# A change to a kernel

A Trainium2 kernel in Tile. Each change is traced through the code before it is run; then its result is given, and at the end why.

## The inputs

From the reference program:

~~~python
D_MODEL = 1024
BATCH = 1
SEQ = 512
DEPTH = 2
GRID_W = 64
CTX_LEN = 256
HEAD_DIM = 64
NA_HEADS = 8
NA_WIDTH = NA_HEADS * HEAD_DIM
WIN_R = 8
WIN_C = 16
GQA_Q_HEADS = 8
GQA_KV_HEADS = 2
GQA_GROUP = GQA_Q_HEADS // GQA_KV_HEADS
GQA_WIDTH = GQA_Q_HEADS * HEAD_DIM
GQA_KV_WIDTH = GQA_KV_HEADS * HEAD_DIM
Q_BLOCK = 128
ROPE_THETA = 10000.0
ROT_AXIS = HEAD_DIM // 2
EPS = 1e-6
SPLIT_SIZES = (NA_WIDTH, NA_WIDTH, GQA_KV_WIDTH, GQA_KV_WIDTH,
               NA_WIDTH, GQA_WIDTH, NA_WIDTH, GQA_WIDTH, D_MODEL, D_MODEL)
KV_COLS = 2 * NA_WIDTH + 2 * GQA_KV_WIDTH
IN_COLS = sum(SPLIT_SIZES)
kernel_name = "hybrid_na_gqa_prefix_dit"
_drawn_inputs = setup_inputs
def setup_inputs(seed: int = 0) -> dict:
    key = jax.random.key(seed)
    ks = jax.random.split(key, 16)
    f32 = jnp.float32
    nrm = lambda k, shape, s: jax.random.normal(k, shape, f32) * s
    return {
        "x": nrm(ks[0], (BATCH, SEQ, D_MODEL), 1.0),
        "c": nrm(ks[1], (BATCH, D_MODEL), 1.0),
        "ctx": nrm(ks[2], (BATCH, CTX_LEN, D_MODEL), 1.0),
        "c_ctx": nrm(ks[3], (D_MODEL,), 1.0),
        "w_ada": nrm(ks[4], (DEPTH, D_MODEL, 3 * D_MODEL), D_MODEL ** -0.5),
        "b_ada": nrm(ks[5], (DEPTH, 3 * D_MODEL), 0.02),
        "norm_g": 1.0 + nrm(ks[6], (DEPTH, D_MODEL), 0.05),
        "w_in": nrm(ks[7], (DEPTH, D_MODEL, IN_COLS), D_MODEL ** -0.5),
        "q_norm_a": 1.0 + nrm(ks[8], (DEPTH, HEAD_DIM), 0.05),
        "k_norm_a": 1.0 + nrm(ks[9], (DEPTH, HEAD_DIM), 0.05),
        "q_norm_b": 1.0 + nrm(ks[10], (DEPTH, HEAD_DIM), 0.05),
        "k_norm_b": 1.0 + nrm(ks[11], (DEPTH, HEAD_DIM), 0.05),
        "rpb": nrm(ks[12], (DEPTH, NA_HEADS, 2 * WIN_R - 1, 2 * WIN_C - 1), 0.1),
        "w_o_a": nrm(ks[13], (DEPTH, NA_WIDTH, D_MODEL), NA_WIDTH ** -0.5),
        "w_o_b": nrm(ks[14], (DEPTH, GQA_WIDTH, D_MODEL), GQA_WIDTH ** -0.5),
        "w_out": nrm(ks[15], (DEPTH, D_MODEL, D_MODEL), D_MODEL ** -0.5),
    }
def setup_inputs(seed=0):
    import zlib
    import numpy as np
    out = dict(_drawn_inputs(seed))
    spreads = {}
    factors = {'b_ada': 3.645,
     'norm_g': 3.98,
     'q_norm_a': 8.0,
     'k_norm_a': 8.0,
     'q_norm_b': 8.0,
     'k_norm_b': 8.0,
     'rpb': 8.0}
    for name, (base, spread) in spreads.items():
        noise = np.random.default_rng([zlib.crc32(name.encode()), seed]).standard_normal(out[name].shape)
        drawn = base * np.exp(spread * noise) if base else spread * noise
        out[name] = __import__('jax').numpy.asarray(drawn.astype(out[name].dtype))
    for name, factor in factors.items():
        out[name] = (out[name] * factor).astype(out[name].dtype)
    return out
~~~

## The kernel

This version passes the check below. Parts that the changes do not touch are left out, as marked.

~~~python
from contextlib import ExitStack
import concourse.bass as bass
import concourse.tile as tile
from concourse import mybir
from concourse._compat import with_exitstack
F32 = mybir.dt.float32
F32R = mybir.dt.float32r
AF = mybir.ActivationFunctionType
ALU = mybir.AluOpType
AX = mybir.AxisListType.X
DM = 1024
NLAT = 512
NCTX = 256
NTOK = NLAT + NCTX
HD = 64
GRID_W = 64
ROWS = 8
KT = DM // 128
EPS = 1e-6
NEG = -1.0e30
# ... lines 21 to 27 stand in the diff
    return ap.bitcast(F32R)
def F(ap):
    return ap.bitcast(F32)
@with_exitstack
def hybrid_kernel(es: ExitStack, tc, x, ctx, cvec, w_ada, b_ada, small, gvec, w_in, w_o_a, w_o_b, w_out,
                  bias_int, bias_edge, rope, ident_d, out):
    nc = tc.nc
    V, S, G, T = nc.vector, nc.scalar, nc.gpsimd, nc.tensor
    cp = es.enter_context(tc.tile_pool(name="cp", bufs=1))
    bigp = es.enter_context(tc.tile_pool(name="bigp", bufs=9))
    wp = es.enter_context(tc.tile_pool(name="wp", bufs=8))
    sp = es.enter_context(tc.tile_pool(name="sp", bufs=3))
    drp = es.enter_context(tc.tile_pool(name="drp", bufs=1, space=bass.MemoryType.DRAM))
    uid = [0]
    def nm(s):
        uid[0] += 1
        return f"{s}_{uid[0]}"
    def big(name):
        return bigp.tile([128, 3072], F32, tag="big", name=nm(name))
# ... lines 47 to 52 left out
        for kind, (bufs, cols) in kinds.items():
            pool = tc.tile_pool(name=nm("ps" + kind), bufs=bufs, space=bass.MemoryType.PSUM)
            pm[kind] = (pm["es"].enter_context(pool), cols)
    def psw(n=512, kind="w"):
        pool, cols = pm[kind]
        return pool.tile([128, cols], F32, tag=kind, name=nm("ps" + kind))[:, :n]
# ... lines 59 to 68 left out
    ident = cp.tile([128, 128], F32, name="ident")
    nc.sync.dma_start(ident, ident_d)
# ... lines 71 to 76 left out
    gbc = cp.tile([128, 4, 64], F32, name="gbc")
    hx0 = [[big("hx") for _ in range(2)] for _ in range(2)]
    yT = [big("yT") for _ in range(2)]
# ... lines 80 to 86 left out
    G.memset(ehalf, -0.5)
    ones = cp.tile([128, 128], F32, name="ones")
    G.memset(ones, 1.0)
    cth = stp.tile([16, 128], F32, name="cth")
    S.activation(cth, crow, AF.Tanh, scale=0.5)
    csl = stp.tile([16, 128], F32, name="csl")
    V.scalar_tensor_tensor(csl, cth, 1.0, crow, ALU.add, ALU.mult)
    V.tensor_scalar(csl, csl, 0.5, None, ALU.mult)
    scol = cp.tile([128, 8, 2], F32, name="scol")
    pt = psw(16, "t")
    T.transpose(pt, csl, ident[0:16, 0:16])
# ... lines 98 to 100 left out
    V.tensor_tensor(sc4[:, :, 2:4], scol, F(sc4[:, :, 0:2]), ALU.subtract)
    gcol = cp.tile([128, 52], F32, name="gcol")
    pt = psw(52, "t")
    T.transpose(pt, stg, ident[0:52, 0:52])
# ... lines 105 to 108 left out
    def mod_finish(l, sums, k0, k1):
        for v in range(2):
            sh, sc = modc[:, l, v, k0:k1], modc[:, l, v, 8 + k0:8 + k1]
            V.tensor_tensor(sh, sums[:, 0, :, v], gcol[:, 16 * l + k0:16 * l + k1], ALU.add)
            V.tensor_tensor(sc, sums[:, 1, :, v], gcol[:, 16 * l + 8 + k0:16 * l + 8 + k1], ALU.add)
            V.tensor_scalar(sc, sc, 1.0, 32.0, ALU.add, ALU.mult)
            V.tensor_tensor(sc, sc, gcol[:, 32 + 8 * l + k0:32 + 8 * l + k1], ALU.mult)
    def ada_half(half, pool):
        row = pool.tile([4, 2, 512], F32, tag="row", name=nm("row"), bufs=1)
        for part in range(2):
            pt = psw()
            c0 = 1024 * part + 512 * half
            for k in range(KT):
                w = pool.tile([128, 512], F32, tag="rawx", name=nm("rawx"), bufs=8)
                nc.sync.dma_start(w, w_ada[0, 128 * k:128 * k + 128, c0:c0 + 512])
                hi = wp.tile([128, 512], F32R, tag="whi", name=nm("whi"))
                S.copy(hi, w)
                lo = wp.tile([128, 512], F32R, tag="wlo", name=nm("wlo"))
                (G if k % 3 == 2 else V).tensor_tensor(lo, w, F(hi), ALU.subtract)
                T.matmul(pt[0:4], sc4[:, k, :], hi, start=k == 0, stop=False)
                T.matmul(pt[0:4], sc4[:, k, :], lo, start=False, stop=k == KT - 1)
            S.copy(row[:, part, :], pt[0:4])
        pt = psw(32, "t")
        for part in range(2):
            for f in range(4):
                T.transpose(pt[:, 16 * part + 4 * f:16 * part + 4 * f + 4],
                            row[:, part, 128 * f:128 * f + 128], ident[0:4, 0:4])
# ... lines 136 to 138 left out
        V.tensor_tensor(sums, sums, pv[:, :, :, 2:4], ALU.add)
        mod_finish(0, sums, 4 * half, 4 * half + 4)
    def ada_steps(l, col0, nv, pool, done):
        st = {}
        def step(k):
            if k == 0:
                st["a"] = [pool.tile([128, 512], F32, tag=f"acc{v}", name=nm("acc"), bufs=1) for v in range(nv)]
# ... lines 146 to 155 left out
    def ada_cols(l, pool):
        sums = cp.tile([128, 2, 8, 2], F32, name=nm("sums"), tag="sums")
        res = []
        for ch in range(4):
            def done(accs, ch=ch):
                pt = psw(8, "t")
                for v in range(2):
                    for f in range(4):
                        T.matmul(pt[:, 2 * f + v:2 * f + v + 1], accs[v][:, 128 * f:128 * f + 128],
# ... lines 165 to 171 left out
    def ada_gate(l, pool, nv):
        gv = pool.tile([128, nv, DM], F32, tag="gate", name=nm("gate"), bufs=1)
        brow = pool.tile([128, DM], F32, tag="brow", name=nm("brow"), bufs=1)
        nc.sync.dma_start(brow, b_ada[l:l + 1, 2048:3072].to_broadcast([128, DM]))
        res = []
        for ch in range(2):
            def done(accs, ch=ch):
                for v in range(nv):
                    pt = psw(512, "t")
                    T.matmul(pt, ones, accs[v], start=True, stop=True)
                    g = gv[:, v, 512 * ch:512 * ch + 512]
                    V.tensor_tensor(g, pt, brow[:, 512 * ch:512 * ch + 512], ALU.add)
                    V.tensor_scalar(g, g, 0.5, None, ALU.mult)
            res += ada_steps(l, 2048 + 512 * ch, nv, pool, done)
        return gv, res
    def rstd(ss, n, eps_n, w):
        a = sp.tile([128, 8], F32, tag="rsa", name=nm("rsa"))
        G.tensor_scalar(a[:, :w], ss, eps_n, None, ALU.add)
        b = sp.tile([128, 8], F32, tag="rsb", name=nm("rsb"))
        G.tensor_tensor(b[:, :w], a[:, :w], ehalf[:, :w], ALU.pow)
        return b[:, :w]
    def make_hx(l, t, xt, hx, pool):
        full = pool.tile([128, 8, 128], F32, tag="full", name=nm("full"), bufs=2)
        ss = sp.tile([128, 1], F32, tag="ss1", name=nm("ss1"))
        S.activation(full.rearrange("p a b -> p (a b)"), xt, AF.Square, accum_out=ss)
        rs = rstd(ss, 1, DM * EPS, 1)
        y = pool.tile([128, DM], F32, tag="y", name=nm("y"), bufs=1)
        V.tensor_scalar(y, xt, rs, None, ALU.mult)
        v = 0 if t < 4 else 1
        full = pool.tile([128, 8, 128], F32, tag="full", name=nm("full"), bufs=2)
        for h in range(2):
            pt = psw(512, "t")
            for k in range(4):
                T.transpose(pt[:, 128 * k:128 * k + 128], y[:, 512 * h + 128 * k:512 * h + 128 * k + 128], ident)
            for k in range(4):
                kk = 4 * h + k
                S.activation(full[:, kk, :], pt[:, 128 * k:128 * k + 128], AF.Identity,
                             bias=modc[:, l, v, kk:kk + 1], scale=modc[:, l, v, 8 + kk:9 + kk])
            hi = hx[0][h].rearrange("p (k n) -> p k n", k=4)[:, :, 128 * t:128 * t + 128]
            lo = hx[1][h].rearrange("p (k n) -> p k n", k=4)[:, :, 128 * t:128 * t + 128]
            V.tensor_copy(R(hi), full[:, 4 * h:4 * h + 4, :])
            V.tensor_tensor(R(lo), full[:, 4 * h:4 * h + 4, :], hi, ALU.subtract)
    def start_y(t, pool, yT):
        xt = xts0[t]
        junk = pool.tile([128, DM], F32, tag="junk", name=nm("junk"), bufs=1)
        ss = sp.tile([128, 1], F32, tag="ss1", name=nm("ss1"))
        S.activation(junk, xt, AF.Square, accum_out=ss)
        rs = rstd(ss, 1, DM * EPS, 1)
        V.tensor_scalar(xt, xt, rs, None, ALU.mult)
        for h in range(2):
            pt = psw(512, "t")
            for k in range(4):
                T.transpose(pt[:, 128 * k:128 * k + 128], xt[:, 512 * h + 128 * k:512 * h + 128 * k + 128], ident)
            d = yT[h].rearrange("p (k n) -> p k n", k=4)[:, :, 128 * t:128 * t + 128]
            (S.copy if h else V.tensor_copy)(d, pt.rearrange("p (k n) -> p k n", k=4))
    def start_mod(k, yT, hx):
        d = yT[k // 4].rearrange("p (k n) -> p k n", k=4)[:, k % 4, :]
        for v, (n0, n1) in enumerate(((0, 512), (512, 768))):
            V.tensor_scalar(d[:, n0:n1], d[:, n0:n1], modc[:, 0, v, 8 + k:9 + k], modc[:, 0, v, k:k + 1],
                            ALU.mult, ALU.add)
        hi, lo = hx_k(hx, 0, k), hx_k(hx, 1, k)
        S.copy(R(hi), d)
        (G if k % 3 == 2 else V).tensor_tensor(R(lo), d, hi, ALU.subtract)
    def load_w(src, col0, n, nk, lo_eng, k0=0):
        res = []
        for k in range(k0, k0 + nk):
            raw = raw_tile()
            nc.sync.dma_start(raw[:, :n], src[128 * k:128 * k + 128, col0:col0 + n])
            hi = wp.tile([128, 512], F32R, tag="whi", name=nm("whi"))
            S.copy(hi[:, :n], raw[:, :n])
            lo = wp.tile([128, 512], F32R, tag="wlo", name=nm("wlo"))
            e = lo_eng(k)
            e.tensor_tensor(lo[:, :n], raw[:, :n], F(hi[:, :n]), ALU.subtract)
            res.append((hi, lo))
        return res
    pool_lo = lambda k: G
    mix_lo = lambda k: V if k % 2 == 1 else G
    def hx_k(hx, part, k):
        return hx[part][k // 4].rearrange("p (k n) -> p k n", k=4)[:, k % 4, :]
    def mm3(ps, lhs, rhs, first, last):
        T.matmul(ps, lhs[0], rhs[0], start=first, stop=False)
        T.matmul(ps, lhs[0], rhs[1], start=False, stop=False)
        T.matmul(ps, lhs[1], rhs[0], start=False, stop=last)
    def tok_mm(ps, w, n, a, t, k0, k1):
        for k in range(k0, k1):
            hi, lo = a(0, k), a(1, k)
            mm3(ps, (R(hi[:, 128 * t:128 * t + 128]), R(lo[:, 128 * t:128 * t + 128])),
                (w[k][0][:, :n], w[k][1][:, :n]), k == 0, k == KT - 1)
    def tok_proj(w, n, a, t, evac):
        ps = psw(n)
        tok_mm(ps, w, n, a, t, 0, KT)
        evac(t, ps)
    def chan_proj(w, f, a, n0, n1, evac):
        ps = psw(n1 - n0)
        nk = len(w)
        for k in range(nk):
            hi, lo = a(0, k), a(1, k)
            mm3(ps, (w[k][0][:, 128 * f:128 * f + 128], w[k][1][:, 128 * f:128 * f + 128]),
                (R(hi[:, n0:n1]), R(lo[:, n0:n1])), k == 0, k == nk - 1)
        evac(f, n0, n1, ps)
    hp = {}
    def run(fill, n):
        for _ in range(min(n, len(fill))):
            fill.pop(0)()
    def head_rstd(ps, nh):
        sq = hp["p"].tile([128, 512], F32, tag="sq", name=nm("sq"), bufs=2)
        S.activation(sq[:, :64 * nh], ps, AF.Square)
        ss = sp.tile([128, 8], F32, tag="ss8", name=nm("ss8"))
        V.tensor_reduce(ss[:, :nh], sq[:, :64 * nh].rearrange("p (h d) -> p h d", d=64), AX, ALU.add)
        return rstd(ss[:, :nh], nh, HD * EPS, nh)
    def mul_heads(dst, ps, rs, nh):
# ... lines 283 to 292 stand in the diff
        V.tensor_tensor(R(lo), ps, hi, ALU.subtract)
    def evac_va(dsts):
        def f(t, ps):
            d = dsts[t // 3].rearrange("p (t n) -> p t n", t=3)[:, t % 3, :]
            d = d.rearrange("p (r q d) -> p r q d", q=4, d=64)
            s = ps.rearrange("p (r e d) -> p r e d", e=2, d=64)
# ... lines 299 to 316 stand in the diff
        qt = 6 if first else 4
        a_hx = lambda part, k: hx_k(hx, part, k)
        spans = [(0, 512), (512, 768)] if first else [(0, 512)]
        W = w_in[l]
        gq = gcol[:, 48 + 2 * l:49 + 2 * l]
# ... lines 322 to 328 stand in the diff
            for t in range(5):
                pss.append(psw())
                tok_mm(pss[t], w, 512, a_hx, t, 0, 4)
# ... lines 332 to 338 stand in the diff
            tok_proj(w, 512, a_hx, 5, ev)
            bg = ada_cols(1, hp["p"])
        else:
# ... lines 342 to 348 stand in the diff
        gk8 = cp.tile([128, 64], F32, name="gk8", tag="gk8")
        G.tensor_scalar(gk8, gbc[:, 2 * l + 1, :], 8.0, None, ALU.mult)
        grow = (gbc[:, 2 * l, :], gk8)
        with tc.tile_pool(name=f"rot{l}", bufs=1) as rp:
            cosn = rp.tile([128, 2, 4, 64], F32, name=nm("cosn"))
            nc.sync.dma_start(cosn, rope)
            for i in range(2):
                for j in range(2):
                    G.tensor_tensor(tabs[:, i, j], cosn[:, j],
                                    grow[i].unsqueeze(1).to_broadcast([128, 4, 64]), ALU.mult)
        va = [big("va0"), big("va1")]
        w = load_w(W, C_AV, 512, KT, mix_lo)
# ... lines 361 to 383 stand in the diff
                        res.append(lambda f=f, n0=n0, n1=n1: chan_proj(st["w"], f, a_hx, n0, n1, evac))
                return res
            def g_pieces(col0, dst):
                st = {}
                def evac(f, n0, n1, ps):
                    d = dst.rearrange("p (f n) -> p f n", f=4)[:, f, n0:n1]
                    S.activation(d, ps, AF.Tanh, scale=0.5)
                def ld():
                    st["w"] = load_w(W, col0, 512, KT, pool_lo)
                res = [ld]
                for f in range(4):
                    for n0, n1 in spans:
                        res.append(lambda f=f, n0=n0, n1=n1: chan_proj(st["w"], f, a_hx, n0, n1, evac))
                return res
            def softmax_tail(p, n, r, pieces, eng=None):
                V.reciprocal(r, r)
                for i, (c0, c1) in enumerate(pieces):
                    if eng is None:
                        V.tensor_scalar(p[:, c0:c1], p[:, c0:c1], r[:, i:i + 1], 0.5, ALU.mult, ALU.mult)
                    else:
                        G.tensor_scalar(r[:, i:i + 1], r[:, i:i + 1], 0.5, None, ALU.mult)
                        G.tensor_tensor(p[:, c0:c1], p[:, c0:c1],
                                        r[:, i:i + 1].to_broadcast([128, c1 - c0]), ALU.mult)
            def transpose_split(blocks, n0=0, n1=512):
                pt = psw(512, "t")
                for src, c0 in blocks:
                    if c0 is None:
                        T.transpose(pt.rearrange("p (s n) -> p s n", n=64)[:, 0:8:7, :], src, ident)
                    else:
                        T.transpose(pt[:, c0:c0 + 128], src, ident)
                hi = att["p"].tile([128, 512], F32R, tag="pth", name=nm("pth"))
                lo = att["p"].tile([128, 512], F32R, tag="ptl", name=nm("ptl"))
                S.copy(hi[:, n0:n1], pt[:, n0:n1])
                V.tensor_tensor(lo[:, n0:n1], pt[:, n0:n1], F(hi[:, n0:n1]), ALU.subtract)
                return hi, lo
            def head_out(po, e, dst):
                n = dst.shape[-1]
                m, o = 64 * e, 64 * (1 - e)
                t1 = att["p"].tile([128, 512], F32, tag="ho", name=nm("ho"), bufs=1)
# ... lines 423 to 465 stand in the diff
                    T.matmul(ps[:, c0:c0 + n], q, sl(kl), start=False, stop=True)
            def cut(a, b):
                return lambda k: k[:, a:b]
            def ctx_scores(q, kh, kl):
                pss = ps_score()
# ... lines 471 to 480 stand in the diff
                softmax_tail(p, 512, r, [(0, 256), (256, 512)])
                return p
            def ctx_values(p, vsl, dst, e):
                hi, lo = transpose_split(
                    [(p[:, 256 * i + 128 * k:256 * i + 128 * k + 128], 256 * k + 128 * i)
                     for k in range(2) for i in range(2)])
                po = psw(256, "v")
                for k in range(2):
                    T.matmul(po, vsl(4 + k), hi[:, 256 * k:256 * k + 256], start=k == 0, stop=False)
                    T.matmul(po, vsl(4 + k), lo[:, 256 * k:256 * k + 256], start=False, stop=k == 1)
                head_out(po, e, dst)
            def p_tile():
                return att["p"].tile([128, att["w"]], F32, tag="p", name=nm("p"), bufs=att["np"])
            def ps_score(n=512):
                return psw(n, "s")
            def open_att(name, width, n_p):
                st = ExitStack()
                att["p"] = st.enter_context(tc.tile_pool(name=name, bufs=2))
                att["w"], att["np"] = width, n_p
                return st
            open_ps(w=(2, 512), t=(2, 512), s=(3, 512), v=(1, 512))
            na_es = open_att(f"na{l}", 512, NP_NA)
            za = big("za")
            fill = z_pieces(C_AZ, za)
            bint = att["p"].tile([128, 512], F32, tag="bint", name=nm("bint"), bufs=1)
            bedg = att["p"].tile([128, 512], F32, tag="bedg", name=nm("bedg"), bufs=1)
            V.memset(bint[:, 256:512], 0.0)
            V.memset(bedg[:, 256:512], 0.0)
            V.memset(bedg[0:64, 128:256], NEG)
            V.memset(bedg[64:128, 0:128], NEG)
            def load_bias(h):
                nc.sync.dma_start(bint[:, 0:256], bias_int[l, h])
# ... lines 513 to 536 stand in the diff
                for i in range(4):
                    pss = ps_score()
                    qi = q[:, 128 * i:128 * i + 128]
                    if i == 0:
                        scores(pss, qi, kh, kl, [(0, 128, cut(0, 128)), (128, 384, cut(384, 768))])
                    else:
                        o = 128 * (i - 1)
                        step = 512 - o
                        def sl(k, o=o, step=step):
                            a = k[:, o:o + 256]
                            return bass.AP(tensor=a.tensor, offset=a.offset,
                                           ap=[a.ap[0], [step, 2], [1, 256]])
# ... lines 549 to 558 stand in the diff
                    ps_.append(p)
                return ps_
            def na_values(h, ps_):
                pe, p0, p1, p2 = ps_
                e = h % 2
                def vsl(t):
                    d = va[t // 3].rearrange("p (t n) -> p t n", t=3)[:, t % 3, :]
                    return R(d[:, 128 * h:128 * h + 128])
                po = psw(512, "v")
                for k in range(2):
                    c0 = 256 + 128 * k
                    hi, lo = transpose_split(
                        [(pe[:, c0:c0 + 128], None)]
                        + [(pp[:, c0:c0 + 128], 64 + 128 * i) for i, pp in enumerate((p0, p1, p2))])
                    T.matmul(po, vsl(4 + k), hi, start=k == 0, stop=False)
                    T.matmul(po, vsl(4 + k), lo, start=False, stop=False)
                hi, lo = transpose_split([(pe[:, 0:128], None), (p0[:, 0:128], 64), (p0[:, 128:256], 192),
                                          (p1[:, 0:128], 320)], 0, 448)
                for a in (hi, lo):
                    T.matmul(po[:, 0:192], vsl(0), a[:, 0:192], start=False, stop=False)
                    T.matmul(po[:, 64:320], vsl(1), a[:, 192:448], start=False, stop=False)
                hi, lo = transpose_split([(pe[:, 128:256], None), (p1[:, 128:256], 64), (p2[:, 0:128], 192),
                                          (p2[:, 128:256], 320)], 64, 512)
                for a in (hi, lo):
                    T.matmul(po[:, 192:448], vsl(2), a[:, 64:320], start=False, stop=False)
                    T.matmul(po[:, 320:512], vsl(3), a[:, 320:512], start=False, stop=a is lo)
                zv = za.rearrange("p (f n) -> p f n", f=4)
# ... lines 586 to 610 stand in the diff
                    if first:
                        e = h % 2
                        zv = dst.rearrange("p (f n) -> p f n", f=4)
                        ctx_values(st[1], vsl, zv[64 * e:64 * e + 64, h // 2, 512:768], e)
                return g
            run(fill, 1 + len(spans))
            pipeline(fill, na_first, values_of(za, na_values))
            na_es.close()
            open_ps(w=(5, 512), t=(3, 512))
# ... lines 620 to 632 stand in the diff
                S.copy(R(d[:, :, 2, :]), s)
                V.tensor_tensor(R(d[:, :, 1, :]), s, d[:, :, 0, :], ALU.subtract)
# ... lines 635 to 649 stand in the diff
            bp_es.close()
            gq_es = open_att(f"gq{l}", 768, NP_GQ)
# ... lines 652 to 670 stand in the diff
                    pss = ps_score(768)
# ... lines 672 to 680 stand in the diff
                return ps_
            def gq_values(h, ps_):
                e, kv = h % 2, h // 4
                def vsl(t):
                    return R(vb[:, t, kv, 64 * e:64 * e + 128])
                po = psw(512, "v")
                for k in range(6):
                    hi, lo = transpose_split([(pp[:, 128 * k:128 * k + 128], 128 * i)
                                              for i, pp in enumerate(ps_)])
                    T.matmul(po, vsl(k), hi, start=k == 0, stop=False)
                    T.matmul(po, vsl(k), lo, start=False, stop=k == 5)
                zv = zb.rearrange("p (f n) -> p f n", f=4)
# ... lines 693 to 704 stand in the diff
        with tc.tile_pool(name=f"mrg{l}", bufs=1) as mp:
            open_ps(w=(6, 512), t=(2, 512))
            extra = lambda name: mp.tile([128, 3072], F32, tag="extra", name=nm(name))
            gv, bg = ada_gate(l, mp, 2 if first else 1)
            tgb[0], tga[1], tgb[1] = big("tgb0"), big("tga1"), extra("tgb1")
            fill = g_pieces(C_GB, tgb[0]) + g_pieces(C_GA + 512, tga[1]) + g_pieces(C_GB + 512, tgb[1])
            per_bg = -(-len(bg) // len(fill))
            while fill:
                run(fill, 1)
                run(bg, per_bg)
            run(bg, len(bg))
            def hilo(src, name):
                hi, lo = big(name + "h"), big(name + "l")
                sv = src.rearrange("p (f n) -> p f n", f=4)
                hv = hi.rearrange("p (f n) -> p f n", f=4)
                lv = lo.rearrange("p (f n) -> p f n", f=4)
                for f in range(4):
                    S.copy(R(hv[:, f, :ntok]), sv[:, f, :ntok])
                    G.tensor_tensor(R(lv[:, f, :ntok]), sv[:, f, :ntok], hv[:, f, :ntok], ALU.subtract)
                return hv, lv
            gate_a = hilo(za, "ga")
            gate_b = hilo(zb, "gb")
            ach = {"a": lambda part, k: gate_a[part][:, k, :], "b": lambda part, k: gate_b[part][:, k, :]}
            mg = []
            for half in range(2):
                ta = tga[half].rearrange("p (f n) -> p f n", f=4)
                tb = tgb[half].rearrange("p (f n) -> p f n", f=4)
                mh, ml = big("mh"), big("ml")
# ... lines 733 to 735 left out
                def evac_a(f, n0, n1, ps, ta=ta):
                    V.scalar_tensor_tensor(ta[:, f, n0:n1], ta[:, f, n0:n1], 1.0, ps, ALU.add, ALU.mult)
                def evac_b(f, n0, n1, ps, ta=ta, tb=tb, mhv=mhv, mlv=mlv):
                    a, b = ta[:, f, n0:n1], tb[:, f, n0:n1]
                    V.scalar_tensor_tensor(b, b, 1.0, ps, ALU.add, ALU.mult)
                    V.tensor_tensor(a, a, b, ALU.add)
                    S.copy(R(mhv[:, f, n0:n1]), a)
                    V.tensor_tensor(R(mlv[:, f, n0:n1]), a, mhv[:, f, n0:n1], ALU.subtract)
                for br, wd, ev in (("a", w_o_a, evac_a), ("b", w_o_b, evac_b)):
                    w = load_w(wd[l], 512 * half, 512, 4, mix_lo)
                    for f in range(4):
                        for n0, n1 in spans:
                            chan_proj(w, f, ach[br], n0, n1, ev)
            nt = 6 if first else 4
            xv = [a.rearrange("p (t n) -> p t n", t=3) for a in (big("xt0"), extra("xt1"))]
            xts = []
            for t in range(nt):
                xt = xv[t // 3][:, t % 3, :]
                nc.sync.dma_start(xt, x_src(t) if first else xs1[128 * t:128 * t + 128, :])
                xts.append(xt)
            a_m = lambda part, k: mg[k // 4][part][:, k % 4, :]
            for n in range(2):
                w = load_w(w_out[l], 512 * n, 512, KT, mix_lo)
                def evac_o(t, ps, n=n):
                    cs = slice(512 * n, 512 * n + 512)
                    t1 = mp.tile([128, 512], F32, tag="t1", name=nm("t1"), bufs=2)
                    V.tensor_tensor(t1, ps, gv[:, 0 if t < 4 else 1, cs], ALU.mult)
                    xt = xts[t]
                    V.tensor_tensor(xt[:, cs], xt[:, cs], t1, ALU.add)
                    if not first:
                        nc.sync.dma_start(o_lat[16 * t:16 * t + 16][:, :, cs], xt[:, cs])
# ... lines 767 to 771 left out
                for t in range(nt):
                    tok_proj(w, 512, a_m, t, evac_o)
                    run(late, len(late) - 1)
                run(late, len(late))
# ... lines 776 to 780 left out
    def second_half():
        ada_half(1, npool)
        nc.sync.dma_start(gbc, gvec.to_broadcast([128, 256]))
# ... lines 784 to 788 left out
    def nxt():
        if not hx1:
            hx1.extend([[big("hx") for _ in range(2)] for _ in range(2)])
# ... lines 792 to 794 left out
_INS = ['x', 'ctx', 'cvec', 'w_ada', 'b_ada', 'small', 'gvec', 'w_in', 'w_o_a', 'w_o_b', 'w_out',
        'bias_int', 'bias_edge', 'rope', 'ident']
_OUTS = [((1, 512, 1024), 'float32')]
def _layout(inputs):
# ... lines 799 to 814 left out
    half = 16
    inv = (1.0 / (np.float32(10000.0) ** (np.arange(half, dtype=np.float32) / np.float32(half)))).astype(np.float32)
    tok = np.arange(NLAT)
    row, col = (tok % 8).astype(np.float32), (tok // 8).astype(np.float32)
    cs, sn = [], []
    for pos in (row, col):
        ang = pos[:, None] * inv[None, :]
        cc, ss = np.cos(ang).astype(np.float32), np.sin(ang).astype(np.float32)
        cs += [cc, cc]
# ... lines 824 to 841 left out
    for i, (shape, dtype) in enumerate(_OUTS):
# ... lines 843 to 849 left out
~~~

## The check

Each version is built for the chip and then run in the instruction-level simulator with its race detector on. The run must end, and the outputs must be finite and agree with the reference within bounds. A version can fail by a data race, a semaphore race, a deadlock, NaN or inf, wrong values, a read of memory that it has not written, or a refusal by the build. The simulator fills memory that was never written with NaN and refuses most reads of bytes that still belong to an earlier tile. Tile gives a tile its slot at its first write; tiles of one tag take their slots in the order in which the code first writes them, while other ready work may be reordered; a deadlock over slots is found when the kernel is built.

## Change 1, to the kernel above

~~~diff
--- before.py
+++ after.py
@@ -21,7 +21,7 @@
 NP_NA = 8
 NP_GQ = 7
 NA_POOL = (1, 3)
-GQ_POOL = (3,)
+GQ_POOL = (1, 3)
 C_AK, C_AV, C_BKV, C_AQ, C_BQ, C_AZ, C_BZ, C_GA, C_GB = (
     0, 512, 1024, 1280, 1792, 2304, 2816, 3328, 4352)
 def R(ap):
@@ -283,10 +283,32 @@
         V.tensor_tensor(dst.rearrange("p (h d) -> p h d", d=64),
                         ps.rearrange("p (h d) -> p h d", d=64),
                         rs.unsqueeze(2).to_broadcast([128, nh, 64]), ALU.mult)
-    def evac_na(dst):
+    def to_channels(y, npair, dst, t, perm, g):
+        n = 128 * npair
+        pt = psw(n, "t")
+        for j in range(npair):
+            T.transpose(pt[:, 128 * j:128 * j + 128], y[:, 128 * j:128 * j + 128], ident)
+        if perm and t in (0, 3):
+            src = pt.rearrange("p (j s n) -> p j s n", j=npair, s=2)
+            d = dst[:, :, 0:512].rearrange("p j (s n) -> p j s n", n=64)
+            if t == 0:
+                d = d[:, :, 0:3:2, :]
+            else:
+                src, d = src[:, :, ::-1, :], d[:, :, 1:8:6, :]
+        else:
+            c0 = 128 * t + (64 if perm and t < 4 else 0)
+            src = pt.rearrange("p (j n) -> p j n", j=npair)
+            d = dst[:, :, c0:c0 + 128]
+        if g is None:
+            S.copy(d, src)
+        else:
+            S.activation(d, src, AF.Copy, scale=g)
+    def evac_na(dst, perm, g):
         def f(t, ps):
             rs = head_rstd(ps, 8)
-            mul_heads(dst[:, 512 * t:512 * t + 512], ps, rs, 8)
+            y = hp["p"].tile([128, 512], F32, tag="y", name=nm("y"), bufs=2)
+            mul_heads(y, ps, rs, 8)
+            to_channels(y, 4, dst, t, perm, g)
         return f
     def split_v(ps, hi, lo, hi_src=None):
         S.copy(R(hi), ps)
@@ -299,18 +321,20 @@
             hi, lo = d[:, :, 0:4:3, :], d[:, :, 1:3, :]
             split_v(s, hi, lo)
         return f
-    def rope_heads(dst, ps, rs, nh, ta, tb):
-        n = 64 * nh
+    def rope_heads(npair, ps, rs, ta, tb, dst, t):
+        nh, n = 2 * npair, 128 * npair
         y = hp["p"].tile([128, 512], F32, tag="ry", name=nm("ry"), bufs=3)
         mul_heads(y[:, :n], ps, rs, nh)
+        r = hp["p"].tile([128, 512], F32, tag="rr", name=nm("rr"), bufs=3)
         yv = y[:, :n].rearrange("p (h d) -> p h d", d=64)
-        dv = dst.rearrange("p (h d) -> p h d", d=64)
-        V.tensor_tensor(dv, yv, ta.unsqueeze(1).to_broadcast([128, nh, 64]), ALU.mult)
+        rv = r[:, :n].rearrange("p (h d) -> p h d", d=64)
+        V.tensor_tensor(rv, yv, ta.unsqueeze(1).to_broadcast([128, nh, 64]), ALU.mult)
         if tb is not None:
             G.tensor_tensor(yv, yv, tb.unsqueeze(1).to_broadcast([128, nh, 64]), ALU.mult)
-            dg = dst.rearrange("p (g s j) -> p g s j", s=2, j=16)
+            rg = r[:, :n].rearrange("p (g s j) -> p g s j", s=2, j=16)
             yg = y[:, :n].rearrange("p (g s j) -> p g s j", s=2, j=16)
-            G.tensor_tensor(dg, dg, yg[:, :, ::-1, :], ALU.add)
+            G.tensor_tensor(rg, rg, yg[:, :, ::-1, :], ALU.add)
+        to_channels(r, npair, dst, t, False, None)
     def layer(l, hx, nxt, mid):
         first = l == 0
         ntok = NTOK if first else NLAT
@@ -322,7 +346,7 @@
         gk = cp.tile([128, 1], F32, name=nm("gk"))
         V.tensor_scalar(gk, gcol[:, 49 + 2 * l:50 + 2 * l], 8.0, None, ALU.mult)
         bgp_es = ExitStack()
-        ka = big("ka")
+        kav = big("ka").rearrange("p (j n) -> p j n", j=4)
         if first:
             w = load_w(W, C_AK, 512, 4, mix_lo)
             pss = []
@@ -332,7 +356,7 @@
             mid()
             w += load_w(W, C_AK, 512, 4, mix_lo, 4)
             hp["p"] = bgp_es.enter_context(tc.tile_pool(name=f"cp{l}", bufs=1))
-            ev = evac_na(ka)
+            ev = evac_na(kav, False, gk)
             for t in range(5):
                 tok_mm(pss[t], w, 512, a_hx, t, 4, 8)
                 ev(t, pss[t])
@@ -342,7 +366,7 @@
             hp["p"] = bgp_es.enter_context(tc.tile_pool(name=f"cp{l}", bufs=1))
             w = load_w(W, C_AK, 512, KT, mix_lo)
             for t in range(6):
-                tok_proj(w, 512, a_hx, t, evac_na(ka))
+                tok_proj(w, 512, a_hx, t, evac_na(kav, False, gk))
             bg = []
         per_bg = -(-len(bg) // (6 + qt))
         tabs = cp.tile([128, 2, 2, 4, 64], F32, name="tabs", tag="tabs")
@@ -361,23 +385,23 @@
         for t in range(6):
             tok_proj(w, 512, a_hx, t, evac_va(va))
             run(bg, per_bg)
-        qa = big("qa")
+        qav = big("qa").rearrange("p (j n) -> p j n", j=4)
         w = load_w(W, C_AQ, 512, KT, mix_lo)
         for t in range(qt):
-            tok_proj(w, 512, a_hx, t, evac_na(qa))
+            tok_proj(w, 512, a_hx, t, evac_na(qav, True, gq))
             run(bg, per_bg)
         run(bg, len(bg))
         bgp_es.close()
         att = {}
         if True:
-            def z_pieces(col0, dst):
+            def z_pieces(col0, dst, eng=pool_lo):
                 st = {}
                 def evac(f, n0, n1, ps):
                     d = dst.rearrange("p (f n) -> p f n", f=4)[:, f, n0:n1]
                     S.activation(d, ps, AF.Tanh, scale=0.5)
                     V.scalar_tensor_tensor(d, d, 1.0, ps, ALU.add, ALU.mult)
                 def ld():
-                    st["w"] = load_w(W, col0, 512, KT, pool_lo)
+                    st["w"] = load_w(W, col0, 512, KT, eng)
                 res = [ld]
                 for f in range(4):
                     for n0, n1 in spans:
@@ -423,43 +447,30 @@
                 S.copy(t1[m:m + 64, :n], po[o:o + 64, :n])
                 V.tensor_tensor(t1[m:m + 64, :n], po[m:m + 64, :n], t1[m:m + 64, :n], ALU.add)
                 G.tensor_tensor(dst, dst, t1[m:m + 64, :n], ALU.mult)
-            def split_rows(src, hi, lo, g):
-                if len(src.shape) == 3:
-                    hi, lo = (a.rearrange("p (s n) -> p s n", n=64) for a in (hi, lo))
-                if g is None:
-                    S.copy(hi, src)
-                    V.tensor_tensor(lo, src, F(hi), ALU.subtract)
-                else:
-                    S.activation(hi, src, AF.Copy, scale=g)
-                    V.scalar_tensor_tensor(lo, src, g, F(hi), ALU.mult, ALU.subtract)
             def rows(a, half):
                 return a[64 * half:64 * half + 64]
-            def stage_k(ps, c0, c1, kh, kl, g):
-                for e in range(2):
-                    gg = None if g is None else rows(g, e)
-                    split_rows(rows(ps, e), rows(kh[e], e)[:, c0:c1], rows(kl[e], e)[:, c0:c1], gg)
-                    S.copy(rows(kh[e], 1 - e)[:, c0:c1], F(rows(kh[e], e)[:, c0:c1]))
-            def stage_q(ps, c0, c1, qs, g, half):
-                for e in range(2):
-                    gg = None if g is None else rows(g, e)
-                    split_rows(rows(ps, e), rows(qs[e], half(e))[:, c0:c1], rows(qs[e], 1 - half(e))[:, c0:c1], gg)
-            def k_tiles():
-                kh = [att["p"].tile([128, 768], F32R, tag=f"kh{e}", name=nm("kh"), bufs=1) for e in range(2)]
-                kl = [att["p"].tile([128, 768], F32R, tag=f"kl{e}", name=nm("kl"), bufs=1) for e in range(2)]
-                for e in range(2):
-                    V.tensor_scalar(rows(kl[e], 1 - e).rearrange("p (a b) -> p a b", b=128),
+            def k_tile(e, zero):
+                kh = att["p"].tile([128, 768], F32R, tag=f"kh{e}", name=nm("kh"), bufs=1)
+                kl = att["p"].tile([128, 768], F32R, tag=f"kl{e}", name=nm("kl"), bufs=1)
+                if zero:
+                    V.tensor_scalar(rows(kl, 1 - e).rearrange("p (a b) -> p a b", b=128),
                                     rows(ones, 1 - e).unsqueeze(1).to_broadcast([64, 6, 128]),
                                     0.0, None, ALU.mult)
                 return kh, kl
-            def q_tiles():
+            def stage_k(src, e, kh, kl, dup):
+                k = rows(src, e)
+                V.tensor_copy(rows(kh, e), k)
+                S.copy(rows(kh, 1 - e), k)
+                G.tensor_tensor(rows(kl, e), k, F(rows(kh, e)), ALU.subtract)
+                if dup:
+                    S.copy(rows(kl, 1 - e), F(rows(kl, e)))
+            def stage_q(src, e):
                 n = 768 if first else 512
-                return [att["p"].tile([128, n], F32R, tag=f"qs{e}", name=nm("qs"), bufs=1) for e in range(2)]
-            def load_k(src, kh, kl, g):
-                for t0, t1 in ((0, 4), (4, 6)):
-                    pt = psw(128 * (t1 - t0), "t")
-                    for t in range(t0, t1):
-                        T.transpose(pt[:, 128 * (t - t0):128 * (t - t0) + 128], src(t), ident)
-                    stage_k(pt, 128 * t0, 128 * t1, kh, kl, g)
+                qs = att["p"].tile([128, n], F32R, tag=f"qs{e}", name=nm("qs"), bufs=1)
+                q = rows(src, e)[:, :n]
+                S.copy(rows(qs, e), q)
+                V.tensor_tensor(rows(qs, 1 - e), q, F(rows(qs, e)), ALU.subtract)
+                return qs
             def scores(ps, q, kh, kl, cuts):
                 for c0, n, sl in cuts:
                     T.matmul(ps[:, c0:c0 + n], q, sl(kh), start=True, stop=False)
@@ -471,10 +482,10 @@
                 for i in range(2):
                     scores(pss, q[:, 512 + 128 * i:640 + 128 * i], kh, kl,
                            [(256 * i, 256, cut(512, 768))])
-                mx = sp.tile([128, 2], F32, tag="mx", name=nm("mx"), bufs=4)
+                mx = sp.tile([128, 2], F32, tag="mx", name=nm("mx"), bufs=8)
                 V.tensor_reduce(mx, pss.rearrange("p (i n) -> p i n", i=2), AX, ALU.max, negate=True)
                 p = p_tile()
-                r = sp.tile([128, 2], F32, tag="r", name=nm("r"), bufs=4)
+                r = sp.tile([128, 2], F32, tag="r", name=nm("r"), bufs=8)
                 for i in range(2):
                     S.activation(p[:, 256 * i:256 * i + 256], pss[:, 256 * i:256 * i + 256], AF.Exp,
                                  bias=mx[:, i:i + 1], accum_out=r[:, i:i + 1])
@@ -513,24 +524,6 @@
                 for i in range(2):
                     nc.sync.dma_start(bedg[64 * i:64 * i + 64, 128 * i:128 * i + 128],
                                         bias_edge[l, h, 64 * i:64 * i + 64])
-            def na_stage(j, kh, kl):
-                qs = q_tiles()
-                cs = slice(128 * j, 128 * j + 128)
-                kv = ka.rearrange("p (t n) -> p t n", t=6)
-                qv = qa.rearrange("p (t n) -> p t n", t=6)
-                load_k(lambda t: kv[:, t, cs], kh, kl, gk)
-                pt = psw(512, "t")
-                for t in range(4):
-                    T.transpose(pt[:, 128 * t:128 * t + 128], qv[:, t, cs], ident)
-                stage_q(pt[:, 64:448], 128, 512, qs, gq, lambda e: e)
-                ends = pt.rearrange("p (s n) -> p s n", n=64)[:, 0:8:7, :]
-                stage_q(ends, 0, 128, qs, gq, lambda e: e)
-                if first:
-                    pt = psw(256, "t")
-                    for t in range(2):
-                        T.transpose(pt[:, 128 * t:128 * t + 128], qv[:, 4 + t, cs], ident)
-                    stage_q(pt, 512, 768, qs, gq, lambda e: e)
-                return qs
             def na_scores(h, q, kh, kl):
                 load_bias(h)
                 ps_ = []
@@ -549,10 +542,10 @@
                         for kk, b in ((kh, True), (kl, False)):
                             T.matmul(pss.rearrange("p (s n) -> p s n", s=2), qi, sl(kk), start=b, stop=not b)
                     p = p_tile()
-                    mx = sp.tile([128, 2], F32, tag="mx", name=nm("mx"), bufs=4)
+                    mx = sp.tile([128, 2], F32, tag="mx", name=nm("mx"), bufs=8)
                     V.tensor_tensor_reduce(p[:, :512], pss, bedg if i == 0 else bint, -1.0, 3e38,
                                            ALU.add, ALU.min, mx[:, 0:1])
-                    r = sp.tile([128, 2], F32, tag="r", name=nm("r"), bufs=4)
+                    r = sp.tile([128, 2], F32, tag="r", name=nm("r"), bufs=8)
                     S.activation(p[:, :512], p[:, :512], AF.Exp, bias=mx[:, 0:1], scale=-1.0,
                                  accum_out=r[:, 0:1])
                     softmax_tail(p, 512, r[:, 0:1], [(0, 512)], G if i in NA_POOL else None)
@@ -586,25 +579,24 @@
                 head_out(po, e, zv[64 * e:64 * e + 64, h // 2, 0:512])
                 return vsl
             def pipeline(fill, scores_of, values_of):
-                per = -(-len(fill) // 8)
+                n = len(fill)
                 prev = None
                 for h in range(8):
                     st = scores_of(h)
-                    run(fill, per)
                     if prev is not None:
                         values_of(h - 1, prev)
+                    run(fill, len(fill) - n * (8 - h) // 9)
                     prev = st
                 values_of(7, prev)
                 run(fill, len(fill))
-            hold = {}
-            akh, akl = k_tiles()
+            akt = [k_tile(e, True) for e in range(2)]
             def na_first(h):
-                if h % 2 == 0:
-                    hold["q"] = na_stage(h // 2, akh, akl)
-                e = h % 2
-                q = hold["q"][e]
-                ps_ = na_scores(h, q, akh[e], akl[e])
-                return ps_, ctx_scores(q, akh[e], akl[e]) if first else None
+                j, e = h // 2, h % 2
+                kh, kl = akt[e]
+                stage_k(kav[:, j, :], e, kh, kl, False)
+                q = stage_q(qav[:, j, :], e)
+                ps_ = na_scores(h, q, kh, kl)
+                return ps_, ctx_scores(q, kh, kl) if first else None
             def values_of(dst, f):
                 def g(h, st):
                     vsl = f(h, st[0])
@@ -620,13 +612,13 @@
             bp_es = ExitStack()
             hp["p"] = bp_es.enter_context(tc.tile_pool(name=f"bp{l}", bufs=2))
             vb = big("vb")[:, 0:2304].rearrange("p (t h n) -> p t h n", t=6, h=2)
-            kb = big("kb")[:, 0:768].rearrange("p (t n) -> p t n", t=6)
+            kbv = big("kb")[:, 0:768].rearrange("p (j n) -> p j n", j=1)
             def evac_bkv(t, ps):
                 rs = head_rstd(ps[:, 0:128], 2)
                 if t < 4:
-                    rope_heads(kb[:, t, :], ps[:, 0:128], rs, 2, tabs[:, 1, 0, t], tabs[:, 1, 1, t])
+                    rope_heads(1, ps[:, 0:128], rs, tabs[:, 1, 0, t], tabs[:, 1, 1, t], kbv, t)
                 else:
-                    rope_heads(kb[:, t, :], ps[:, 0:128], rs, 2, gk8, None)
+                    rope_heads(1, ps[:, 0:128], rs, gk8, None, kbv, t)
                 s = ps[:, 128:256].rearrange("p (h d) -> p h d", d=64)
                 d = vb[:, t].rearrange("p h (q d) -> p h q d", d=64)
                 S.copy(R(d[:, :, 0, :]), s)
@@ -635,15 +627,14 @@
             w = load_w(W, C_BKV, 256, KT, mix_lo)
             for t in range(6):
                 tok_proj(w, 256, a_hx, t, evac_bkv)
-            qb = big("qb")
+            qbv = big("qb").rearrange("p (j n) -> p j n", j=4)
             w = load_w(W, C_BQ, 512, KT, mix_lo)
             def evac_bq(t, ps):
                 rs = head_rstd(ps, 8)
-                d = qb[:, 512 * t:512 * t + 512]
                 if t < 4:
-                    rope_heads(d, ps, rs, 8, tabs[:, 0, 0, t], tabs[:, 0, 1, t])
+                    rope_heads(4, ps, rs, tabs[:, 0, 0, t], tabs[:, 0, 1, t], qbv, t)
                 else:
-                    rope_heads(d, ps, rs, 8, gbc[:, 2 * l, :], None)
+                    rope_heads(4, ps, rs, gbc[:, 2 * l, :], None, qbv, t)
             for t in range(qt):
                 tok_proj(w, 512, a_hx, t, evac_bq)
             zb = big("zb")
@@ -652,19 +643,10 @@
             open_ps(w=(1, 512), t=(2, 512), s=(2, 1024), v=(1, 512))
             tga = [big("tga0"), None]
             tgb = [None, None]
-            fill = z_pieces(C_BZ, zb) + g_pieces(C_GA, tga[0])
-            gkh, gkl = k_tiles()
-            load_k(lambda t: kb[:, t, :], gkh, gkl, None)
-            qv = qb.rearrange("p (t n) -> p t n", t=6)
-            def gq_stage(j):
-                qs = q_tiles()
-                cs = slice(128 * j, 128 * j + 128)
-                for t0, t1 in ((0, 4), (4, 6)) if first else ((0, 4),):
-                    pt = psw(128 * (t1 - t0), "t")
-                    for t in range(t0, t1):
-                        T.transpose(pt[:, 128 * (t - t0):128 * (t - t0) + 128], qv[:, t, cs], ident)
-                    stage_q(pt, 128 * t0, 128 * t1, qs, None, lambda e: j // 2)
-                return qs
+            fill = z_pieces(C_BZ, zb, mix_lo) + g_pieces(C_GA, tga[0])
+            gkt = [k_tile(e, False) for e in range(2)]
+            for e in range(2):
+                stage_k(kbv[:, 0, :], e, gkt[e][0], gkt[e][1], True)
             def gq_scores(q, kh, kl):
                 ps_ = []
                 for i in range(4):
@@ -672,9 +654,9 @@
                     scores(pss, q[:, 128 * i:128 * i + 128], kh, kl,
                            [(0, 512, cut(0, 512)), (512, 256, cut(512, 768))])
                     p = p_tile()
-                    mx = sp.tile([128, 2], F32, tag="mx", name=nm("mx"), bufs=4)
+                    mx = sp.tile([128, 2], F32, tag="mx", name=nm("mx"), bufs=8)
                     V.tensor_reduce(mx[:, 0:1], pss, AX, ALU.max, negate=True)
-                    r = sp.tile([128, 2], F32, tag="r", name=nm("r"), bufs=4)
+                    r = sp.tile([128, 2], F32, tag="r", name=nm("r"), bufs=8)
                     S.activation(p, pss, AF.Exp, bias=mx[:, 0:1], accum_out=r[:, 0:1])
                     softmax_tail(p, 768, r[:, 0:1], [(0, 768)], G if i in GQ_POOL else None)
                     ps_.append(p)
@@ -693,12 +675,10 @@
                 head_out(po, e, zv[64 * e:64 * e + 64, h // 2, 0:512])
                 return vsl
             def gq_first(h):
-                if h % 2 == 0:
-                    hold["q"] = gq_stage(h // 2)
-                e, kv = h % 2, h // 4
-                q = hold["q"][e]
-                ps_ = gq_scores(q, gkh[kv], gkl[kv])
-                return ps_, ctx_scores(q, gkh[kv], gkl[kv]) if first else None
+                kh, kl = gkt[h // 4]
+                q = stage_q(qbv[:, h // 2, :], h % 2)
+                ps_ = gq_scores(q, kh, kl)
+                return ps_, ctx_scores(q, kh, kl) if first else None
             run(fill, 1 + len(spans))
             pipeline(fill, gq_first, values_of(zb, gq_values))
             gq_es.close()
~~~

### Trace

1. Hunks in order.
 - `GQ_POOL` becomes (1, 3): one more softmax scaling goes to GpSimd.
 - `to_channels` is new: PE transposes into a "t" PSUM tile, then one ScalarE evacuation into a channel-major view. `evac_na` gains tag "y" (2 x 2 KiB), `rope_heads` gains tag "rr" (3 x 2 KiB).
 - `ka`, `qa`, `kb`, `qb` become `(j n)` views of the same big tiles.
 - `z_pieces` gains `eng`. `split_rows`, `k_tiles`, `q_tiles`, `load_k`, `na_stage` and `gq_stage` go; `k_tile`, `stage_k` and a per-head `stage_q` come.
 - `mx` and `r` go from 4 to 8 buffers.
 - `pipeline` runs `values_of(h - 1, prev)` before the fill and counts fill pieces by a new formula.

2. Does `to_channels` place the permuted queries as the removed code did? The old layout put tokens 0:64 in columns 0:64, tokens 448:512 in 64:128, and tokens 64:448 in 128:512. Now at t=0, `d[:, :, 0:3:2, :]` takes 64-column slots 0 and 2, so tokens 0:64 go to 0:64 and tokens 64:128 go to 128:192. At t=1, c0 = 192; at t=2, c0 = 320. At t=3 the reversed source sends tokens 448:512 to slot 1 and tokens 384:448 to slot 7 (columns 448:512). At t=4 and t=5, c0 is 512 and 640. Every column of 768 is covered once and the mapping matches.

3. Are the operands of `to_channels` legal? The PSUM read is by ScalarE and the write is fp32 to SBUF. `npair` = 4 gives n = 512, one 2 KiB bank, with transposes on disjoint column ranges. With npair = 1, n is 128. The scale is a [128, 1] column, `gq` or `gk`, and `gk` is written just before `big("ka")`. These are sound.

4. Does the split of queries and keys still multiply out? For NA, `stage_k` fills both halves of `kh` with the rounded key, `kl` rows e with the residue, and rows 1-e keep the zeros from `k_tile(e, True)`. `stage_q` puts the high part in rows e and the residue in rows 1-e. The product is kh·(qh+ql) + kl·qh, as before. For GQA the query's high part now sits in rows h%2 rather than rows j//2, but `dup` copies the residue into both halves of `kl`, so kl·(qh+ql) results, which holds for either placement. `kbv` rows 64·kv hold KV head kv, which matches `gkt[h // 4]`.

5. Partition starts: `V.tensor_tensor(rows(qs, 1 - e), q, F(rows(qs, e)), ...)` reads both inputs at partition 64e, so no pair of SBUF inputs starts in different quadrants, the condition the Trainium skill's VectorE page warns about. The GpSimd subtraction touches SBUF only. In layer 1, `[:, :n]` cuts q to 512, the tile's width. Nothing is wrong there.

6. Big slots: nine slots of 12 KiB. In NA of layer 0, four hx tiles, ka, va0, va1, qa and za make nine. In the GQA phase four hx, za, vb, kb, qb and zb make nine, and tga0 needs kb's slot; kb's last read is the `stage_k` loop before the fill, so it frees. The new temporaries live in pools closed before the attention pools open. The full SBUF total cannot be formed, because `raw_tile` and others stand in left-out lines.

7. Does the new `pipeline` order still write z before `head_out` reads it? `head_out` ends with `G.tensor_tensor(dst, dst, t1[m:m + 64, :n], ALU.mult)`, where dst is a slice of za, so it reads za. In the first layer ctx_values gets `zv[64 * e:64 * e + 64, h // 2, 512:768]`. The writer is the z piece of chunk f = h // 2 with span (512, 768).

8. Hand run, layer 0 NA. `z_pieces` returns ld plus 4 x 2 pieces, nine in all. `run(fill, 1 + len(spans))` runs three: ld, f0 (0:512), f0 (512:768). So n = 6, and the remaining pieces are f1a, f1b, f2a, f2b, f3a, f3b. After each head, `run(fill, len(fill) - n * (8 - h) // 9)` leaves 6·(8-h)//9:
 - h=0: 48//9 = 5 left, f1a done.
 - h=1: values(0) reads f0, good; 42//9 = 4 left, f1b done.
 - h=2: values(1) reads f0; 36//9 = 4 left, none run.
 - h=3: values(2) reads f1, both spans done; 30//9 = 3 left, f2a done.
 - h=4: values(3) reads f1; 24//9 = 2 left, f2b done.
 - h=5: values(4) reads f2, both done; 18//9 = 2 left, none run.
 - h=6: values(5) reads f2; 12//9 = 1 left, f3a done.
 - h=7: values(6) reads f3, both spans, but f3b (chunk 3, columns 512:768) is still in `fill`. Only afterwards does 6//9 = 0 run it.

9. Is that read real? `na_first` returns `ctx_scores(...)` when `first`, and `values_of` calls `ctx_values` with h=6, e=0, so dst is za[0:64, chunk 3, 512:768]. In code order no instruction has written those columns of za by then. The old loop ran one piece per head before values, so seven calls at h=7 had emptied the six pieces; the new order together with the new count lost that cover. Tile follows the code's order of accesses, so it makes the later f3b write wait behind this read and does not move the write forward.

10. What do the bytes hold? The big tiles before za are four hx, two yT, ka, va0, va1, qa: ten for nine slots, so za reuses a slot of an earlier tile, and za itself has written only other columns. The read meets bytes still belonging to an earlier tile, which the simulator refuses. Were it let through, f3b would later overwrite the product and give finite wrong values, but that is met later.

11. Other fills. Layer 1 NA has n = 3: left after h=2 is 2, after h=4 is 1, after h=6 is 0, so f1, f2 and f3 each arrive in time. GQA in layer 0 has 18 - 3 = 15 pieces; after h=6 only 3 are left and z's six are long done. In layer 1, n = 10 - 2 = 8, with 7 done after h=6 and three needed. Only layer 0 NA is short.

12. `mx` and `r` at 8 buffers add a few bytes. `GQ_POOL` adds a GpSimd scaling on SBUF operands only. Neither raises a fault.

13. Weighing: the one certain fault, on every schedule, is the read of za chunk 3, columns 512:768, by head 6's context output before its writer. The forecast is that the simulator stops at that GpSimd read, as a read of bytes not written by za.

Verdict before the run: it reads memory that it has not written, or goes out of bounds (chance of passing: 4 in 100).

### Result

The version read memory that it had not written, or went out of bounds.

~~~text
RuntimeError: Attempt to read data for sbuf tensor za_376_1612 (id: 335) accessed memory that's potentially conflicting with
  - yT_8_91 (line 46, id: 15)
~~~

## Trying a fix

Steps 8 to 10 found it. `za_376_1612` (id 335) is za, and `yT_8_91` (line 46, id 15) is the earlier slot owner. The count with 9 leaves one of six pieces for head 6; all must be issued by the end of h=6, which 7 and 8 supply.

~~~diff
--- before.py
+++ after.py
@@ -586,5 +586,5 @@
                     if prev is not None:
                         values_of(h - 1, prev)
-                    run(fill, len(fill) - n * (8 - h) // 9)
+                    run(fill, len(fill) - n * (7 - h) // 8)
                     prev = st
                 values_of(7, prev)
~~~

With n = 6 the pieces left after h = 0 to 6 are 5, 4, 3, 3, 2, 1, 0, so chunks 1, 2 and 3 are complete before heads 2, 4 and 6 read them. With n = 3, 15 and 8 the z pieces also arrive in time. Values still precede the fill. Buffer counts stay the same; the remaining risk is another schedule for slots, or a wrong value or race later in the run that the early stop hid. Chance of passing: 88 in 100.

The patched version passed the check.

The pass confirms that the pieces now reach each head in time, in both layers. The patch cures the fault: the z piece precedes the read in the code, with values still ahead of the fill. In layer 0's NA call the piece that ran between `values_of(6, ...)` and `values_of(7, prev)` now runs before `values_of(6, ...)`. Layer 0's GQA call also runs its pieces earlier, though it did not fall short: one piece instead of two between those two calls, and none instead of one after `values_of(7, prev)`. Layer 1's GQA call still runs one piece between them, and its NA call ran none there before the patch either. The patched version was not run on a chip.

## Why change 1 failed

The deciding rule, that the simulator refuses most reads of bytes that still belong to an earlier tile, comes from the check. Before the change, one piece ran per head ahead of the values, which emptied the six pieces by h=5. A chip would be harmed by the code's own order (not run): stale bytes are multiplied, then the late piece overwrites the product, so head 6's context output is left unmultiplied by attention.

The trace in hindsight. Step 8 decided it: its hand run leaves one piece at h=7, and the recount gives 5, 4, 4, 3, 2, 2, 1, 0, as written. Step 10's slot argument holds too.

Step 9 is false in "seven calls at h=7 had emptied the six pieces": in the old loop eight calls precede `values_of(6, ...)`, and the six pieces are gone after the call at h=5. The conclusion drawn there stands.

Step 6 left its space total open because of left-out lines; the patched version was built and passed with the same buffers, so the space sufficed. Step 11's clearing of the other fills recounts correctly.

To carry over. When a change moves a consumer ahead of a fill step or alters how many queued pieces run per trip, count the pieces issued before each consumer, in every layer, against the chunk and column span it reads, the last span included.
